# A change to a kernel

A Trainium2 kernel in Tile. Each change is traced through the code before it is run; then its result is given, and at the end why.

## The inputs

From the reference program:

~~~python
D_MODEL = 1024
BATCH = 1
SEQ = 256
DEPTH = 4
N_MIXERS = 3
HEAD_DIM = 64
PLE_DIM = 256
D_FF = 4 * D_MODEL
NORM_EPS = 1e-6
NEG_INF = -1e30
Q_BLOCK = 128
REL_BUCKETS = 32
REL_MAX_DIST = 128
REL_HEADS = D_MODEL // HEAD_DIM
DA_HEADS = D_MODEL // (2 * HEAD_DIM)
DA_IN = 3 * D_MODEL
NSA_HEADS = D_MODEL // HEAD_DIM
NSA_KV_GROUPS = 4
NSA_GROUP_SIZE = NSA_HEADS // NSA_KV_GROUPS
NSA_CMP_LEN = 32
NSA_CMP_STRIDE = 16
NSA_CMP_HIDDEN = 256
NSA_SEL_LEN = 64
NSA_TOP_N = 16
NSA_WINDOW = 512
NSA_Q_CHUNK = 64
NSA_FORCE_SCORE = 1e4
NSA_KV_DIM = NSA_KV_GROUPS * HEAD_DIM
NSA_IN = NSA_HEADS * HEAD_DIM + 6 * NSA_KV_DIM + 3 * NSA_HEADS
FOX_HEADS = D_MODEL // HEAD_DIM
FOX_IN = 3 * D_MODEL + FOX_HEADS
N_DA = (DEPTH + 2) // 3
N_NSA = (DEPTH + 1) // 3
N_FOX = DEPTH // 3
kernel_name = 'hybrid_diff_nsa_fox_trunk'
_drawn_inputs = setup_inputs
def setup_inputs(seed: int = 0) -> dict:
    key = jax.random.key(seed)
    ks = list(jax.random.split(key, 24))
    def nrm(i, shape, scale):
        return jax.random.normal(ks[i], shape, jnp.float32) * scale
    D = D_MODEL
    return {
        'x': nrm(0, (BATCH, SEQ, D), 1.0),
        'p': nrm(1, (DEPTH, BATCH, SEQ, PLE_DIM), 1.0),
        'rel_bias': nrm(2, (REL_BUCKETS, REL_HEADS), 0.5),
        'norm_g': 1.0 + nrm(3, (DEPTH, 4, D), 0.02),
        'mlp_w1': nrm(4, (DEPTH, D, D_FF), D ** -0.5),
        'mlp_w2': nrm(5, (DEPTH, D_FF, D), D_FF ** -0.5),
        'ple_w': nrm(6, (DEPTH, PLE_DIM, D), PLE_DIM ** -0.5),
        'ple_gate_w': nrm(7, (DEPTH, D, D), D ** -0.5),
        'da_w_in': nrm(8, (N_DA, D, DA_IN), D ** -0.5),
        'da_lambda': nrm(9, (N_DA, 4, HEAD_DIM), 0.1),
        'da_subln': 1.0 + nrm(10, (N_DA, 2 * HEAD_DIM), 0.02),
        'da_w_out': nrm(11, (N_DA, D, D), D ** -0.5),
        'nsa_w_in': nrm(12, (N_NSA, D, NSA_IN), D ** -0.5),
        'nsa_cmp_pe': nrm(13, (N_NSA, 2, NSA_CMP_LEN, HEAD_DIM), 0.1),
        'nsa_cmp_w1': nrm(14, (N_NSA, 2, NSA_CMP_LEN * HEAD_DIM, NSA_CMP_HIDDEN), (NSA_CMP_LEN * HEAD_DIM) ** -0.5),
        'nsa_cmp_w2': nrm(15, (N_NSA, 2, NSA_CMP_HIDDEN, HEAD_DIM), NSA_CMP_HIDDEN ** -0.5),
        'nsa_w_out': nrm(16, (N_NSA, D, D), D ** -0.5),
        'fox_w_in': nrm(17, (N_FOX, D, FOX_IN), D ** -0.5),
        'fox_b_f': 3.0 + nrm(18, (N_FOX, FOX_HEADS), 1.0),
        'fox_w_out': nrm(19, (N_FOX, D, D), D ** -0.5),
    }
def setup_inputs(seed=0):
    import zlib
    import numpy as np
    out = dict(_drawn_inputs(seed))
    spreads = {}
    factors = {}
    for name, (base, spread) in spreads.items():
        noise = np.random.default_rng([zlib.crc32(name.encode()), seed]).standard_normal(out[name].shape)
        drawn = base * np.exp(spread * noise) if base else spread * noise
        out[name] = __import__('jax').numpy.asarray(drawn.astype(out[name].dtype))
    for name, factor in factors.items():
        out[name] = (out[name] * factor).astype(out[name].dtype)
    return out
~~~

## The kernel

This version passes the check below. Parts that the changes do not touch are left out, as marked.

~~~python
import math
from contextlib import ExitStack
import numpy as np
import concourse.bass as bass
import concourse.tile as tile
from concourse import mybir
from concourse.masks import make_identity
from concourse._compat import with_exitstack
F32 = mybir.dt.float32
F32R = mybir.dt.float32r
BF16 = mybir.dt.bfloat16
AF = mybir.ActivationFunctionType
ALU = mybir.AluOpType
AX = mybir.AxisListType
P = 128
D = 1024
S = 256
DEPTH = 4
KD = D // P
HD = 64
NH = 16
FF = 4096
PLE = 256
EPS = 1e-6
BIG = 1.0e30
NCMP = 15
NSHIFT = 23
NRAW = 5
QS = "aaaaaaaaaaa"
PACC = {0: 1, 1: 1, 2: 1, 3: 1}
PCB = 2
CW = 2
FILL = {-2: 'q0.c.p.q0.c', 1: 'p.g', 2: 'd0.q1.s01.d1', 3: 's00', 4: 't00.q1', 5: 's10.p.s11', 6: 'p', 7: 't01', 11: 't11.t10.O', 16: 'p'}
NORM = {0: 1, 1: 2, 2: 3, 3: 3}
MEP = 1
BANKS = dict(acc=('acc', 4), pj=('pj', 2), wk=('wk', 2))
MIXS = {0: {'v': 3, 'o': 2, 'd': 0, 'g': 0}, 1: {'v': 6, 'o': 2, 'd': 8, 'g': 1}, 2: {'v': 3, 'o': 6, 'd': 1, 'g': 0}, 3: {'v': 6, 'o': 2, 'd': 0, 'g': 0}}
LAG = {0: {'o': ((0, 0), (13, 13)), 'd': ((6, 6), (10, 10)), 'g': ((0, 0), (0, 1)), 'u': ((7,), (5,)), 'i': ((0,), (2,))}, 1: {'o': ((10, 10), (12, 12)), 'd': ((9, 9), (10, 10)), 'g': ((0, 0), (0, 0)), 'u': ((6,), (6,)), 'i': ((13,), (1,))}, 2: {'o': ((10, 11), (12, 12)), 'd': ((10, 10), (7, 7)), 'g': ((0, 0), (9, 9)), 'u': ((7,), (6,)), 'i': ((0,), (1,))}, 3: {'o': ((0, 0), (13, 13)), 'd': ((6, 6), (14, 14)), 'g': ((0, 0), (0, 0)), 'u': ((7,), (5,)), 'i': ((0,), (0,))}}
ST_N = 4
ST_W = 11
TAIL = [0, 512, 768, 1024]
OPJ = {0: 1, 1: 0, 2: 1, 3: 1}
ORDN = [(0, 0, 0), (0, 0, 1), (0, 1, 0), (0, 0, 2), (0, 1, 1), (0, 0, 3), (0, 1, 2), (0, 1, 3), (1, 1, 0), (1, 1, 1), (1, 0, 0), (1, 1, 2), (1, 1, 3), (1, 0, 1), (1, 0, 2), (1, 0, 3)]
DP = {0: 1, 1: 3, 2: 2, 3: 1}
ES, S4 = 0, 9
NSPLIT = 8
SD = "q0.k0.00.q1.k1.01.10.11.q2.k2.20.21.p.q3.k3.30.p.31"
SEQ = {0: 'K0.Q0.Q1.k0.q0.K1.00.k1.q1.K2.01.Q2.k2.10.q2.20.p.11.21.q3.K3.k3.p.p.p.30.31.O.O.O', 2: 'k1.q2.Q0.q1.q0.10.k0.p.11.k3.q3.00.01.k2.p.20.p.30.21.p.31', 3: 'K0.Q0.Q1.k0.q0.K1.q1.00.k1.K2.01.Q2.k2.10.q2.20.p.11.21.q3.p.k3.p.p.30.31.O.O.O'}
def rel_bucket(dist):
    n = np.maximum(dist, 0)
    nf = np.maximum(n, 1).astype(np.float64)
    large = 16 + np.floor(np.log(nf / 16) / math.log(8) * 16 + 1e-9).astype(np.int64)
    large = np.minimum(large, 31)
    return np.where(n < 16, n, large)
def bucket_table():
    t = np.zeros((33, 512), np.float32)
    v = np.arange(512)
    t[rel_bucket(v - 256), v] = -1.0
    t[32, v] = (v < 256).astype(np.float32)
    return t
def shape_consts():
    i = np.arange(P)
    c = np.zeros((P, 2 * P + 1), np.float32)
    c[:, 0:P] = i[:, None] <= i[None, :]
    c[:, P : 2 * P] = np.where(i[None, :] > i[:, None], BIG, 0.0)
    c[:, 2 * P] = i >= 31
    return c
def backwards(v):
    *rest, (step, n) = [list(z) for z in v.ap]
    return bass.AP(tensor=v.tensor, offset=v.offset + step * (n - 1), ap=[*rest, [-step, n]])
class Trunk:
    def __init__(self, ctx, tc, a):
        self.tc, self.nc, self.a = tc, tc.nc, a
        self.sb = ctx.enter_context(tc.tile_pool(name="sb", bufs=1))
        self.ps = ctx.enter_context(tc.tile_pool(name="ps", bufs=1, space=bass.MemoryType.PSUM))
        self.dr = ctx.enter_context(tc.tile_pool(name="dr", bufs=1, space=bass.MemoryType.DRAM))
        self.n = 0
        self.dq = dict(s=self.nc.sync, g=self.nc.gpsimd, a=self.nc.scalar)
    def t(self, shape, tag, bufs=1, dt=F32):
        self.n += 1
        return self.sb.tile(shape, dt, tag=tag, bufs=bufs, name=f"{tag}_{self.n}")
    def bank(self, tag):
        self.n += 1
        tag, bufs = BANKS[tag]
        return self.ps.tile([P, 512], F32, tag=tag, bufs=bufs, name=f"{tag}_{self.n}")
    def acc(self):
        return [self.bank("acc") for _ in range(2)]
    def wk(self):
        return self.bank("wk")
    def cpsum(self):
        return self.wk() if CW == 0 else self.pj() if CW == 1 else self.bank("acc")
    def pj(self):
        return self.bank("pj")
    def big(self):
        z = self.t([P, 2, KD, S], "big", 2, F32R)
        return z[:, 0], z[:, 1], z
    def s4(self, shape, dt=F32):
        return self.t(shape, "s4", S4, dt)
    def m2(self, shape, dt=F32):
        return self.t(shape, "m2", 5, dt)
    def small(self, shape):
        return self.t(shape, "small", 20)
    def es(self, shape):
        return self.t(shape, "es", ES) if ES else self.s4(shape)
    def mid_r(self, shape):
        return self.t(shape, "mid", 6, F32R)
    def mid(self, shape):
        return self.t(shape, "mid", 6)
    def raw(self, src, shape):
        w = self.t([P] + shape, "raw", NRAW)
        dst = w if len(shape) == 2 else w.rearrange("p (k g) r d -> p k (g r d)", g=2)
        self.last_raw = self.nc.sync.dma_start(dst, src)
        return w
    def split(self, w, shape):
        wh = self.t([P] + shape, "wh", NSPLIT, F32R)
# ... lines 116 to 126 left out
    def unit(self, src, k0, nk, c0, nc):
        v = src[k0 * P : (k0 + nk) * P, c0 : c0 + nc].rearrange("(c p) n -> p c n", p=P)
        return self.split(self.raw(v, [nk, nc]), [nk, nc])
    def panel(self, src, c0, nc, nk, early=()):
        us = list(early)
        us += [self.unit(src, k, min(nk, KD - k), c0, nc) for k in range(len(us) * nk, KD, nk)]
        return [tuple(z[:, k % nk, :] for z in us[k // nk]) for k in range(KD)]
    def three(self, out, l, r, first, last):
        mm = self.nc.tensor.matmul
        mm(out, l[0], r[0], start=first, stop=False)
        mm(out, l[1], r[0], start=False, stop=False)
        self.mms.append(mm(out, l[0], r[1], start=False, stop=last))
        self.tick()
    def pair(self, out, l, aT, k, first, last):
        mm = self.nc.tensor.matmul
        a = self.both(aT, k)[0]
        mm(out.rearrange("p (z n) -> p z n", z=2), l[0], aT[2][:, :, k, :], start=first, stop=False)
        mm(out[:, :S], l[1], a, start=False, stop=last)
        self.tick()
    def tick(self):
        for e in self.queue:
            e[0] -= 1
        while self.queue and self.queue[0][0] <= 0:
            _, _, fn = self.queue.pop(0)
            fn(True)
    def later(self, n, key, fn):
        if n == 0:
            fn()
        else:
            assert all(e[0] <= n for e in self.queue)
            self.queue.append([n, key, fn])
    def flush(self, keys):
        while any(e[1] in keys for e in self.queue):
            self.queue.pop(0)[2]()
    def tok(self, aT, k, t):
        if self.queue:
            self.flush([(id(aT[0]), t)])
        return tuple(z[:, k, t * P : (t + 1) * P] for z in aT[:2])
    def both(self, aT, k):
        if self.queue:
            self.flush([(id(aT[0]), t) for t in range(2)])
        return aT[0][:, k, :], aT[1][:, k, :]
    def rms(self, src, n_over_cols=1.0 / 32.0):
        nc = self.nc
        junk = self.m2([P, D], BF16)
        ms = self.small([P, 1])
        nc.scalar.activation(junk, src, AF.Square, scale=n_over_cols, accum_out=ms)
        return ms
    def rpow(self, ms, n):
        nc = self.nc
        me = self.small([P, n])
        r = self.small([P, n])
        nc.gpsimd.tensor_scalar(me, ms, EPS, 1.0, op0=ALU.add, op1=ALU.mult)
        nc.gpsimd.tensor_tensor(r, me, self.nhalf[:, :n], op=ALU.pow)
        return r
    def rms_kept(self, t, ms):
        me, r = [self.t([P, 1], z, 4) for z in ("me", "r")]
        self.nc.gpsimd.tensor_scalar(me, ms[0], ms[1], EPS, op0=ALU.add, op1=ALU.add)
        self.nc.gpsimd.tensor_tensor(r, me, self.nhalf[:, :1], op=ALU.pow)
        self.norm[t] = me, r
        return r
    def g_row(self, i, k):
        g = self.t([P, D], "g", 2)
        self.nc.sync.dma_start(g, self.a["norm_g"][i, k : k + 1, :].to_broadcast([P, D]))
        return g
    def transpose_split(self, src, hi, lo, t, scale=None, n=KD, c0=0, lag=()):
        for b in range(0, n, 4):
            fn = lambda pin=False, b=b: self.transpose_split_(src, hi, lo, t, scale, n, c0, b, pin)
            self.later(lag[b // 4] if lag else 0, (id(hi), t), fn)
    def transpose_split_(self, src, hi, lo, t, scale, n, c0, b, pin):
        nc = self.nc
        for b in (b,):
# ... lines 199 to 207 left out
            if scale is None:
                nc.scalar.activation(oh, pv, AF.Copy)
                nc.vector.tensor_tensor(ol, pv, oh.bitcast(F32), op=ALU.subtract)
            else:
                nc.scalar.activation(oh, pv, AF.Copy, scale=scale)
                nc.vector.scalar_tensor_tensor(ol, pv, scale, oh.bitcast(F32), op0=ALU.mult, op1=ALU.subtract)
    def rms_halves(self, halves, scale=1.0 / 32.0):
        nc = self.nc
        ms = self.small([P, 2])
        for n, v in enumerate(halves):
            junk = self.t([P, 512], "junk", 1, BF16)
            nc.scalar.activation(junk, v, AF.Square, scale=scale, accum_out=ms[:, n : n + 1])
            yield
        me, r = self.small([P, 1]), self.small([P, 1])
        (nc.gpsimd if MEP else nc.vector).tensor_scalar(me, ms[:, 0:1], ms[:, 1:2], EPS, op0=ALU.add, op1=ALU.add)
        nc.gpsimd.tensor_tensor(r, me, self.nhalf[:, :1], op=ALU.pow)
        yield r
    def half(self, v, n):
        return v[:, n * 512 : (n + 1) * 512]
    def prenorm(self, t, g, hT, lag=()):
# ... lines 228 to 232 left out
        for n in range(2):
            v = self.half(xn, n)
            if NORM[self.i] == 1 or NORM[self.i] == 3 and n:
                nc.vector.tensor_scalar(v, v, r, None, op0=ALU.mult)
            else:
                nc.scalar.activation(v, v, AF.Copy, scale=r)
        self.transpose_split(xn, hT[0], hT[1], t, lag=lag)
# ... lines 240 to 244 left out
        def half(n):
            nc.vector.scalar_tensor_tensor(self.half(xn, n), self.half(x, n), r, self.half(g, n), op0=ALU.mult, op1=ALU.mult)
# ... lines 247 to 249 left out
        m2 = self.small([P, 1])
        nc.vector.tensor_scalar(m2, ms, EPS, None, op0=ALU.add)
# ... lines 252 to 255 left out
    def after(self, *ops):
        s = ExitStack()
        for z in ops:
            s.enter_context(self.tc.issue_after(z.ins))
        return s
    def start_g(self):
# ... lines 262 to 267 left out
        for n in range(ST_W):
            z = nc.tensor.matmul(pw, self.zero, self.zero[:, 0:1].to_broadcast([P, 512]), start=True, stop=True)
        pt = self.wk()
        with self.after(z):
# ... lines 272 to 275 left out
    def start_half(self, t, n, gc, hT):
# ... lines 277 to 286 left out
        ops = [
            nc.vector.tensor_tensor(z, pt.rearrange("p (c q) -> p c q", q=P), gc[:, ks].unsqueeze(2).to_broadcast([P, 4, P]), op=ALU.mult),
            nc.scalar.activation(oh, z, AF.Copy),
            nc.vector.tensor_tensor(ol, z, oh.bitcast(F32), op=ALU.subtract),
        ]
        return ops[1:]
    def start_late(self, gc, hT):
        with self.tc.high_priority(), self.after(self.mms[7], *self.splits[3]):
            for n in range(2):
                ops = self.start_half(1, n, gc, hT)
        with self.after(*ops):
            self.cor[1] = self.rms_kept(1, (self.rms(self.x[1]), 0.0))
            self.cor_row()
    def postnorm(self, t, y, g, f=None, then=lambda n: None):
        nc = self.nc
        x = self.x[t]
        d = self.s4([P, D])
        z = self.rms_halves(y) if f is None else self.rms_halves(y, f[:, 0:1])
        for n in range(2):
            next(z)
            if f is None:
                nc.vector.tensor_tensor(self.half(d, n), y[n], self.half(g, n), op=ALU.mult)
            else:
                nc.vector.scalar_tensor_tensor(self.half(d, n), y[n], f[:, 1:2], self.half(g, n), op0=ALU.mult, op1=ALU.mult)
        r = next(z)
        for n in range(2):
            nc.vector.scalar_tensor_tensor(self.half(x, n), self.half(d, n), r, self.half(x, n), op0=ALU.mult, op1=ALU.add)
            then(n)
    def lin_a(self, src, c0, aT, done, mix, pj=False, cuts=None, early=()):
        w = self.panel(src, c0, D, 1, early)
        for t in range(2):
            y = [self.pj(), self.pj()] if pj and t == 0 else self.acc()
            at = [self.tok(aT, k, t) for k in range(KD)]
            if cuts and t == 1:
                for c, e in zip(cuts, cuts[1:]):
                    for k in range(KD):
                        self.three(y[c // 512][:, c % 512 : c % 512 + e - c], at[k], (w[k][0][:, c:e], w[k][1][:, c:e]), k == 0, k == KD - 1)
            else:
                self.mul_a(y, at, w, True, mix)
            done(t, y)
    def mul_a(self, y, a, w, first, mix):
        K = len(a)
        last = mix is not None
        m = max(0, K - mix) if last else K
        for k, n in [(k, n) for k in range(m) for n in range(2)] + [(k, n) for n in range(2) for k in range(m, K)]:
            ns = slice(n * 512, (n + 1) * 512)
            self.three(y[n], a[k], (w[k][0][:, ns], w[k][1][:, ns]), first and k == 0, last and k == K - 1)
    def lin_b(self, src, c0, hT, w=None):
        if w is None:
            w = self.panel(src, c0, 256, 4)
        o = self.pj()
        for b in range(2):
            bs = slice(b * P, (b + 1) * P)
            for k in range(KD):
                self.three(
                    o[:, b * S : (b + 1) * S], (w[k][0][:, bs], w[k][1][:, bs]), self.both(hT, k), k == 0, k == KD - 1,
                )
        return o
    def lin_w(self, src, c0, hT):
        w = self.panel(src, c0, 256, 4)
        for b in range(2):
            bs = slice(b * P, (b + 1) * P)
            o = self.pj()
            for k in range(KD):
                self.pair(o, (w[k][0][:, bs], w[k][1][:, bs]), hT, k, k == 0, k == KD - 1)
            yield o
    def consts(self):
        nc, a = self.nc, self.a
        self.ident = self.t([P, P], "ident")
        make_identity(nc, self.ident)
        self.nhalf = self.t([P, 16], "nhalf")
        nc.gpsimd.memset(self.nhalf, -0.5)
        self.zero = self.t([P, P], "zero", 1, BF16)
        nc.gpsimd.memset(self.zero, 0.0)
        self.row = None
    def bias_start(self):
        nc, a = self.nc, self.a
        oh = self.m2([33, 512])
        self.dq["a"].dma_start(oh, a["buckets"])
        tab = self.small([33, NH])
        nc.gpsimd.memset(tab, BIG)
        self.dq["a"].dma_start(tab[0:32, :], a["rel_bias"])
        return oh, tab
    def bias_rows(self):
        nc, a = self.nc, self.a
        oh, tab = self.table
        pr = self.wk()
        nc.tensor.matmul(pr[:NH, :], tab, oh, start=True, stop=True)
        rs = self.m2([NH, 512])
        nc.vector.tensor_copy(rs, pr[:NH, :])
        self.row = self.dr.tile([NH, 512], F32, tag="row", name="row")
        self.dq[QS[0]].dma_start(self.row, rs)
    def bias_blocks(self, cb):
        nc = self.nc
        rows = self.mid([120, 2, P])
        pb = self.wk()
        for z in range(2):
            src = bass.AP(tensor=self.row.tensor, offset=self.row.offset + 129 + 8 * z * 512, ap=[[512, 8], [16, NCMP], [1, P]])
            self.dq[QS[2]].dma_start(rows[:, z, :], src)
            nc.tensor.transpose(pb[:, z * 120 : (z + 1) * 120], rows[:, z, :], self.ident[:120, :120])
        nc.gpsimd.memset(cb, BIG)
        pv = pb[:, : NH * NCMP].rearrange("p (h n) -> p h n", n=NCMP)
        nc.vector.tensor_copy(cb[:, :, 0:NCMP], backwards(pv))
    def bias_load(self, h0):
        nb = self.t([P, 4, S], "nb", 2)
        src = bass.AP(tensor=self.row.tensor, offset=self.row.offset + 512 * h0 + 129, ap=[[1, P], [512, 4], [1, S]])
        self.dq[QS[3]].dma_start(nb, src)
        return nb
    def soft(self, e, sc, n, bias, m=None, s=None):
        nc = self.nc
        if m is None:
            m, s = self.small([P, n]), self.small([P, n])
        for b in range(n):
            nc.vector.tensor_tensor_reduce(
                out=e[:, b, :], in0=sc(b), in1=bias(b), scale=1.0, scalar=3.0e38, op0=ALU.add, op1=ALU.min, accum_out=m[:, b : b + 1],
            )
        for b in range(n):
            nc.scalar.activation(e[:, b, :], e[:, b, :], AF.Exp, bias=m[:, b : b + 1], scale=-1.0, accum_out=s[:, b : b + 1])
        return s
    def evac(self, dst, o, scale=1.0):
        nc = self.nc
        ov = o.rearrange("p (a b) -> p a b", a=2)
        if self.cor:
            rb = self.rb.unsqueeze(1).to_broadcast([P, 2, S])
            nc.vector.scalar_tensor_tensor(dst, ov, scale, rb, op0=ALU.mult, op1=ALU.mult)
        else:
            nc.scalar.activation(dst, ov, AF.Copy, scale=scale)
    def cor_row(self):
        nc = self.nc
        ones = self.mid([P, P])
        nc.gpsimd.memset(ones, 1.0)
        pt = self.wk()
        for t in range(2):
            dg = self.mid([P, P])
            nc.vector.tensor_scalar(dg, self.ident, self.cor[t], None, op0=ALU.mult)
            nc.tensor.matmul(pt[:, t * P : (t + 1) * P], ones, dg, start=True, stop=True)
        self.rb = self.t([P, S], "rb")
        nc.vector.tensor_copy(self.rb, pt[:, :S])
    def v_proj(self, src, c0, hT, between=None):
        vs = []
        def done(t, y):
            v = self.s4([P, D])
            for n in range(2):
                self.nc.scalar.activation(self.half(v, n), y[n], AF.Copy, scale=self.cor.get(t, 1.0))
            vs.append(v)
            if t == 0 and between is not None:
                between()
        self.lin_a(src, c0, hT, done, MIXS[self.i]["v"], early=self.early)
        self.early = []
        return vs
    def diff(self, i, ia, hT):
        nc, a = self.nc, self.a
        w_in = a["da_w_in"][ia]
        def between():
            if self.late is not None:
                self.late()
                self.late = None
            if self.row is None:
                self.bias_rows()
        vs = self.v_proj(w_in, 2 * D, hT, between)
        lam_init = 0.8 - 0.6 * math.exp(-0.3 * i)
        with self.after(self.splits[-1][1]):
            lf = self.mid([P, 4, HD])
            nc.sync.dma_start(lf.rearrange("p a b -> p (a b)"), a["da_lambda"][ia].rearrange("a b -> (a b)").unsqueeze(0).to_broadcast([P, 4 * HD]))
            gs = self.small([P, 1])
            nc.sync.dma_start(gs, a["da_subln"][ia].unsqueeze(1))
            gsl = self.small([P, 1])
            nc.vector.tensor_scalar(gsl, gs, 1.0 - lam_init, None, op0=ALU.mult)
            ll = self.mid([P, HD])
            ld = self.small([P, 2])
            for k in range(2):
# ... lines 458 to 463 left out
        def item(u, t, q, k, shared):
# ... lines 465 to 467 left out
            nk = t + 1
            w = nk * P
            sc = self.scores(q, k, slice(t * P, (t + 1) * P), w)
            es, ss = self.es([P, 2, 2, w]), []
            for c in range(2):
                ss.append(self.soft(es[:, c], lambda b: sc[c][:, b * w : (b + 1) * w], 2, lambda b: backwards(nb[:, 2 * b + c, :w])))
            for _ in range(DP[i]): yield
            rs = [self.small([P, 2]) for _ in range(2)]
            for c in range(2):
                nc.vector.reciprocal(rs[c], ss[c])
            lw = self.small([P, 2])
            nc.vector.scalar_tensor_tensor(lw, ss[0], nlam, rs[1], op0=ALU.mult, op1=ALU.mult)
            pt = self.wk()
            for hh in range(2):
                nc.vector.scalar_tensor_tensor(
                    es[:, 0, hh, :], es[:, 1, hh, :], lw[:, hh : hh + 1], es[:, 0, hh, :], op0=ALU.mult, op1=ALU.add,
                )
                for kb in range(nk):
                    z = (hh * nk + kb) * P
                    nc.tensor.transpose(pt[:, z : z + P], es[:, 0, hh, kb * P : (kb + 1) * P], self.ident)
            at = self.m2([P, 2, nk, P])
            nc.scalar.activation(at.rearrange("p a b c -> p (a b c)"), pt[:, : 2 * w], AF.Copy)
            po = self.wk()
            for hh in range(2):
                h = 2 * u + hh
                for kb in range(nk):
                    nc.tensor.matmul(
                        po[:, hh * P : (hh + 1) * P], at[:, hh, kb, :], vs[kb][:, h * P : (h + 1) * P],
                        start=kb == 0, stop=kb == nk - 1,
                    )
            o = self.mid([P, 2, P])
            nc.vector.tensor_tensor(o, po[:, :S].rearrange("p (a b) -> p a b", a=2), rs[0].unsqueeze(2).to_broadcast([P, 2, P]), op=ALU.mult)
            ms = self.small([P, 2])
            oj = self.mid([P, P])
            for hh in range(2):
                nc.vector.scalar_tensor_tensor(oj, o[:, hh, :], 1.0 / P, o[:, hh, :], op0=ALU.mult, op1=ALU.mult, accum_out=ms[:, hh : hh + 1])
            r = self.rpow(ms, 2)
            yield
            on = self.mid([P, 2, P])
            nc.vector.tensor_tensor(on, o, r.unsqueeze(2).to_broadcast([P, 2, P]), op=ALU.mult)
            self.transpose_split(on.rearrange("p a b -> p (a b)"), oT[0], oT[1], t, scale=gsl, n=2, c0=2 * u, lag=LAG[self.i]["i"][t] if u == 3 else ())
        self.heads(w_in, self.w_out, hT, item, SEQ[i])
        return oT
    def scores(self, q, k, qs, w):
        sc = self.acc()
        for hh in range(2):
            for c in range(2):
                cs = slice(c * HD, (c + 1) * HD)
                self.nc.tensor.matmul(sc[c][:, hh * w : (hh + 1) * w], q[cs, hh, qs], k[cs, hh, :w], start=True, stop=True)
        return sc
    def pipeline(self, items):
        live = []
        for it in items:
            live.append(it)
            live = [g for g in live if next(g, self) is not self]
        while live:
            live = [g for g in live if next(g, self) is not self]
    def heads(self, w_in, w_out, hT, item, seq):
        qk, ws = {}, {}
        shared = {u: {} for u in range(4)}
        def items():
            for z in seq.replace(".", " ").split():
                if z[0] in "qkQK":
                    u, w = int(z[1]), "qk".index(z[0].lower())
                    if (w, u) not in ws:
                        ws[w, u] = self.panel(w_in, w * D + 256 * u, 256, 4)
                    if z[0] in "QK":
                        continue
                    if u not in qk:
                        qk[u] = self.s4([P, 2, 2, S])
                    self.evac(qk[u][:, w], self.lin_b(w_in, w * D + 256 * u, hT, ws[w, u]), 1.0 if w else -0.125)
                elif z == "O":
                    self.early.append(self.unit(w_out, len(self.early), 1, 0, D))
                elif z == "p":
                    next(self.ple)
                else:
                    u, t = int(z[0]), int(z[1])
                    yield item(u, t, qk[u][:, 0], qk[u][:, 1], shared[u])
        self.pipeline(items())
    def fox(self, i, hT):
        nc, a = self.nc, self.a
        w_in = a["fox_w_in"][0]
        wf = self.m2([P, KD, NH])
        nc.sync.dma_start(wf, w_in[:, 3 * D :].rearrange("(c p) n -> p c n", p=P))
        tris = self.mid([P, 2, P])
        nc.sync.dma_start(tris, a["consts"][:, 0 : 2 * P].rearrange("p (a b) -> p a b", a=2))
        triu, tri_big = tris[:, 0, :], tris[:, 1, :]
        ones = self.mid([P, P])
        nc.gpsimd.memset(ones, 1.0)
        bf = self.small([NH, 1])
        nc.sync.dma_start(bf, a["fox_b_f"][0].unsqueeze(1))
        wfh, wfl = self.mid_r([P, KD, NH]), self.mid_r([P, KD, NH])
        nc.scalar.activation(wfh, wf, AF.Copy)
        nc.vector.tensor_tensor(wfl, wf, wfh.bitcast(F32), op=ALU.subtract)
        lf = self.small([P, 2, NH])
        def forget():
            pf = self.pj()
            for k in range(KD):
                self.three(pf[:NH, :S], (wfh[:, k, :], wfl[:, k, :]), self.both(hT, k), k == 0, k == KD - 1)
            z = self.mid([NH, S])
            nc.vector.tensor_scalar(z, pf[:NH, :S], bf, None, op0=ALU.add)
# ... lines 569 to 576 left out
            nc.vector.tensor_copy(lf.rearrange("p a b -> p (a b)"), pl[:, : 2 * NH])
        vs = self.v_proj(w_in, 2 * D, hT, forget)
        pc = self.wk()
        nc.tensor.matmul(pc[:NH, 0:P], lf[:, 0, :], triu, start=True, stop=True)
        nc.tensor.matmul(pc[:NH, P:S], lf[:, 0, :], ones, start=True, stop=False)
        nc.tensor.matmul(pc[:NH, P:S], lf[:, 1, :], triu, start=False, stop=True)
        cs = self.mid([NH, S])
        nc.vector.tensor_copy(cs, pc[:NH, :S])
        crow = self.dr.tile([NH, S], F32, tag="crow", name="crow")
        self.dq[QS[4]].dma_start(crow, cs)
        oT = self.big()
        def item(u, t, q, k, shared):
            if t == 0:
                c1 = shared["c1"] = self.t([P, 4, S], "nb", 2)
                src = bass.AP(tensor=crow.tensor, offset=crow.offset + 4 * u * S, ap=[[0, P], [1, 4 * S]])
                self.dq[QS[5]].dma_start(c1.rearrange("p a b -> p (a b)"), src)
                tri = tri_big.unsqueeze(1).to_broadcast([P, 4, P])
                cb = self.m2([P, 4, P])
                nc.vector.tensor_tensor(cb, c1[:, :, 0:P], tri, op=ALU.add)
                nc.vector.tensor_tensor(c1[:, :, P:S], c1[:, :, P:S], tri, op=ALU.add)
            else:
                cb = shared["c1"]
            nk = t + 1
# ... lines 600 to 606 left out
            for c in range(2):
# ... lines 608 to 610 left out
                for hh in range(2):
                    nc.vector.tensor_scalar(es[:, c, hh, :], es[:, c, hh, :], r[:, hh : hh + 1], None, op0=ALU.mult)
                    for kb in range(nk):
                        z = (hh * nk + kb) * P
                        nc.tensor.transpose(pt[:, z : z + P], es[:, c, hh, kb * P : (kb + 1) * P], self.ident)
                at = self.m2([P, 2, nk, P])
                nc.scalar.activation(at.rearrange("p a b c -> p (a b c)"), pt[:, : 2 * w], AF.Copy)
                for hh in range(2):
                    h = 4 * u + 2 * hh + c
                    for kb in range(nk):
                        nc.tensor.matmul(
                            po[c * HD : (c + 1) * HD, hh * P : (hh + 1) * P], vs[kb][:, h * HD : (h + 1) * HD], at[:, hh, kb, :],
                            start=kb == 0, stop=kb == nk - 1,
                        )
            self.split_out(po[:, :S].rearrange("p (a b) -> p a b", a=2), oT, 2 * u, 2, t)
        self.heads(w_in, self.w_out, hT, item, SEQ[2])
        return oT
    def split_out(self, o, oT, c0, n, t):
        oh, ol = [z[:, c0 : c0 + n, t * P : (t + 1) * P] for z in oT[:2]]
        self.nc.scalar.activation(oh, o, AF.Copy)
        self.nc.vector.tensor_tensor(ol, o, oh.bitcast(F32), op=ALU.subtract)
    def compress_blocks(self, kind, kT):
        nc, a = self.nc, self.a
        pe = self.mid([NH, P])
        nc.sync.dma_start(pe, a["nsa_cmp_pe"][0, kind].rearrange("(j l) d -> j (l d)", l=2))
        pp = self.wk()
        nc.tensor.transpose(pp[:, :NH], pe, self.ident[:NH, :NH])
        peT = self.small([P, NH])
        nc.vector.tensor_copy(peT, pp[:, :NH])
        k2 = self.s4([P, 4, S])
        for l in range(2):
            for z in range(2):
                self.dq[QS[10]].dma_start(k2[l * HD : (l + 1) * HD, z::2, 0 : S - l], kT[z * HD : (z + 1) * HD, :, l:S])
        blk = self.s4([P, 16, 4, 16])
        nc.gpsimd.memset(blk[:, :, :, NCMP:16], 0.0)
        for g in range(4):
            st = k2[:, g, 0:1]
            src = bass.AP(tensor=st.tensor, offset=st.offset, ap=[st.ap[0], [2, 16], [16, NCMP]])
            nc.vector.tensor_tensor(blk[:, :, g, 0:NCMP], src, peT.unsqueeze(2).to_broadcast([P, 16, NCMP]), op=ALU.add)
        return blk
    def compress_up(self, blks, ph):
        ws = {}
        for j in range(16):
            for kind in range(2):
# ... lines 655 to 657 left out
                self.nc.tensor.matmul(
                    ph[kind * HD : (kind + 1) * HD, :256], blks[kind][:, j, :, :].rearrange("p g n -> p (g n)"), ws[kind][:, j % 4, :],
                    start=j == 0, stop=j == 15,
                )
# ... lines 662 to 681 left out
    def compress_down(self, kind, hid, kc):
        nc, a = self.nc, self.a
        w2 = self.mid([P, 2, 2, HD])
        for z in range(2 - kind):
            nc.sync.dma_start(w2[:, :, z, :], a["nsa_cmp_w2"][0, kind].rearrange("(c p) d -> p c d", p=P))
        po = self.wk()
        for c in range(2):
            hv = hid[:, c, 4 * kind : 4 * kind + 4, :].rearrange("p g n -> p (g n)")
            if kind == 0:
                nc.tensor.matmul(po[:, :P], w2[:, c, :, :].rearrange("p z d -> p (z d)"), hv, start=c == 0, stop=c == 1)
            else:
                nc.tensor.matmul(po[:, :HD], hv, w2[:, c, 0, :], start=c == 0, stop=c == 1)
        if kind == 0:
            nc.gpsimd.memset(kc, 0.0)
            kv, pv = [v.rearrange("p (a g n) -> p a g n", a=2, g=2) for v in (kc, po[:, :P])]
            for g2 in range(2):
                rows = slice(g2 * HD, (g2 + 1) * HD)
                nc.vector.tensor_copy(kv[rows, :, g2, :], pv[rows, :, g2, :])
        else:
            nc.gpsimd.memset(kc, 0.0)
            for g in range(4):
                gs = slice(32 * g, 32 * g + 32)
                nc.vector.tensor_copy(kc[gs, g, :], po[gs, :HD])
    def nsa(self, i, hT):
        nc, a = self.nc, self.a
        w_in = a["nsa_w_in"][0]
        C0 = NH * HD
        if self.row is None:
            self.bias_rows()
# ... lines 711 to 720 left out
        va = self.s4([P, 2, 2, 256])
        vs = [va[:, 0], va[:, 1]]
        w_vs = self.panel(w_in, C0 + 768, 256, 4)
        w_vw = self.panel(w_in, C0 + 1280, 304, 3)
        w_kv = self.panel(w_in, C0, 512, 2)
        kvT = self.s4([P, 4, S])
        for t in range(2):
            y = self.acc()
            for k in range(KD):
                self.three(y[0][:, :256], self.tok(hT, k, t), w_vs[k], k == 0, k == KD - 1)
            for k in range(KD):
                self.three(y[1][:, :304], self.tok(hT, k, t), w_vw[k], k == 0, k == KD - 1)
            for z in range(2):
                nc.scalar.activation(vs[t][:, z], y[z][:, :256], AF.Copy)
            nc.vector.tensor_copy(gp[:, t, :], y[1][:, 256:304])
            o = self.pj()
            for k in range(KD):
                self.three(o, self.tok(hT, k, t), w_kv[k], k == 0, k == KD - 1)
            kv = self.m2([P, 512])
            nc.scalar.activation(kv, o, AF.Copy)
            pt = self.wk()
            for c in range(4):
                nc.tensor.transpose(pt[:, c * P : (c + 1) * P], kv[:, c * P : (c + 1) * P], self.ident)
            nc.scalar.activation(kvT[:, :, t * P : (t + 1) * P], pt.rearrange("p (c q) -> p c q", q=P), AF.Copy)
        nc.scalar.activation(gv, gv, AF.Exp, scale=-1.0)
        nc.vector.tensor_scalar(gv, gv, 1.0, None, op0=ALU.add)
        nc.vector.reciprocal(gv, gv)
        nc.vector.tensor_scalar(gate[:, 0, :, 0], gate[:, 0, :, 0], row, None, op0=ALU.mult)
        def fill(n):
            for z in FILL.get(n, "").replace(".", " ").split():
                if z[0] == "c":
                    if "ph" not in cmp:
                        cmp["ph"] = self.cpsum()
                        cmp["up"] = self.compress_up(blks, cmp["ph"])
                    next(cmp["up"])
                elif z[0] == "g":
                    cmp["hid"] = self.compress_gelu(cmp["ph"])
                elif z[0] == "d":
                    self.compress_down(int(z[1]), cmp["hid"], (kcT, vcd)[int(z[1])])
                elif z[0] == "s":
                    soft2[z[1:]] = cmp_soft(int(z[1]), int(z[2]), qt[int(z[1])])
                    next(soft2[z[1:]])
                elif z[0] == "t":
                    next(soft2[z[1:]])
                    soft2[z[1:]] = None
                elif z[0] == "q":
                    next(qs[int(z[1])])
                elif z[0] == "p":
                    next(self.ple)
                elif z[0] == "Q":
                    q_load(int(z[1]))
                elif z[0] == "O":
                    self.early.append(self.unit(self.w_out, len(self.early), 1, 0, D))
            if n > 0:
                for ap, t in last:
                    if (ap, t) in po4 and soft2.get(f"{ap}{t}", 1) is None and n >= last[ap, t] + DP[i]:
                        finish(ap, t)
        qt, po4, soft2 = {}, {}, {}
        last = {(z[0], z[1]): n + 1 for n, z in enumerate(ORDN)}
        cmp = {}
        blks = [self.compress_blocks(kind, kvT[:, 2 * kind : 2 * kind + 2, :]) for kind in range(2)]
        oT = self.big()
        q_ws = {}
        def q_load(ap):
            if ap in q_ws:
                return
            src = w_in[:, 512 * ap : 512 * ap + 512].rearrange("(c p) n -> p c n", p=P)
            us = q_ws[ap] = []
            for k in range(0, KD, 2):
                w = self.raw(src[:, k : k + 2, :], [4, 4, HD])
                us.append(self.split(w.rearrange("p k r d -> p r k d"), [4, 4, HD]))
        def q_pair(ap):
            q_load(ap)
            us = q_ws[ap]
            q = qt[ap] = self.s4([P, 4, S])
            for r2 in range(2):
                o = self.pj()
                for rr in range(2):
                    r = 2 * r2 + rr
                    for k in range(KD):
                        st = [z[:, r, 2 * (k % 2) : 2 * (k % 2) + 2, :].rearrange("p g d -> p (g d)") for z in us[k // 2]]
                        self.three(o[:, rr * S : (rr + 1) * S], st, self.both(hT, k), k == 0, k == KD - 1)
                nc.scalar.activation(q[:, 2 * r2 : 2 * r2 + 2, :].rearrange("p a b -> p (a b)"), o, AF.Copy, scale=-0.125)
                yield
        qs = [q_pair(ap) for ap in range(2)]
        pcT = self.s4([P, 2, 4, P])
        def cmp_soft(ap, t, qt):
            qs = slice(t * P, (t + 1) * P)
            v = self.mid([P, 8, NCMP])
            sc = self.wk()
            sv = sc[:, :S].rearrange("p (r g n) -> p r g n", r=4, g=2)
            for r in range(4):
                nc.tensor.matmul(sc[:, r * 64 : (r + 1) * 64], qt[:, r, qs], kcT[:, 64 * ap : 64 * ap + 64], start=True, stop=True)
            for g2 in range(2):
                g = 2 * ap + g2
                nc.vector.tensor_tensor(
                    v[:, 4 * g2 : 4 * g2 + 4, :], sv[:, :, g2, :NCMP], ncb[:, 4 * g : 4 * g + 4, 8 * (1 - t) : 8 * (1 - t) + NCMP], op=ALU.add,
                )
            m = self.small([P, 8])
            nc.vector.tensor_reduce(m, v, axis=AX.X, op=ALU.min)
            nc.vector.tensor_tensor(v, v, m.unsqueeze(2).to_broadcast([P, 8, NCMP]), op=ALU.subtract)
            nc.scalar.activation(v, v, AF.Exp, scale=-1.0)
            s = self.small([P, 8])
            nc.vector.tensor_reduce(s, v, axis=AX.X, op=ALU.add)
            nc.vector.reciprocal(s, s)
            nc.vector.tensor_tensor(s, s, gate[:, t, 8 * ap : 8 * ap + 8, 0], op=ALU.mult)
            pc = self.t([P, 4, 2, 32], "pc", PCB)
            nc.gpsimd.memset(pc, 0.0)
            for g2 in range(2):
                nc.vector.tensor_tensor(
                    pc[:, :, g2, 0:NCMP], v[:, 4 * g2 : 4 * g2 + 4, :], s[:, 4 * g2 : 4 * g2 + 4].unsqueeze(2).to_broadcast([P, 4, NCMP]), op=ALU.mult,
                )
            yield
            pt = self.wk()
            for r in range(4):
                nc.tensor.transpose(pt[0:HD, r * P : (r + 1) * P], pc[:, r, :, :].rearrange("p g n -> p (g n)"), self.ident)
            nc.scalar.activation(pcT[ap * HD : (ap + 1) * HD, t].rearrange("p a b -> p (a b)"), pt[0:HD, :], AF.Copy)
            yield
        fill(-4)
        ksw = self.s4([P, 2, 2, S])
        for z, c in ((0, 512), (1, 1024)):
            o = self.lin_b(w_in, C0 + c, hT)
            nc.scalar.activation(ksw[:, :, z, :], o.rearrange("p (a b) -> p a b", a=2), AF.Copy)
            fill(z - 3)
        def item(ap, t, j, qt, nbs):
            nk = t + 1
            w = nk * P
            qs = slice(t * P, (t + 1) * P)
            sc = self.acc()
            es = self.es([P, 2, 2, w])
            m, s = self.small([P, 4]), self.small([P, 4])
            rows = (j, j ^ 1)
            for g2, r in enumerate(rows):
                hs = slice(g2 * HD, (g2 + 1) * HD)
                nc.tensor.matmul(sc[g2][:, : 2 * w].rearrange("p (z k) -> p z k", z=2), qt[hs, r, qs], ksw[hs, ap, :, :w], start=True, stop=True)
            for g2, r in enumerate(rows):
                zs = slice(2 * g2, 2 * g2 + 2)
                self.soft(es[:, g2], lambda b: sc[g2][:, b * w : (b + 1) * w], 2, lambda b: backwards(nbs[g2][:, r, :w]), m[:, zs], s[:, zs])
            for _ in range(DP[i]): yield
            rs = self.small([P, 2, 2])
            nc.vector.reciprocal(rs.rearrange("p a b -> p (a b)"), s)
            h0, h1 = 8 * ap + rows[0], 8 * ap + 4 + rows[1]
            nc.vector.tensor_tensor(rs, rs, gate[:, t, h0 : h1 + 1 : h1 - h0, 1:3], op=ALU.mult)
            if (ap, t) not in po4:
                po4[ap, t] = self.pj()
                nc.tensor.matmul(po4[ap, t], self.zero[0:1, :], self.zero[0:1, 0:1].to_broadcast([1, 512]), start=True, stop=False)
            ats = []
            for g2 in range(2):
                e = es[:, g2]
                pt = self.wk()
                for z in range(2):
                    nc.vector.tensor_scalar(e[:, z, :], e[:, z, :], rs[:, g2, z : z + 1], None, op0=ALU.mult)
                    for kb in range(nk):
                        zz = (z * nk + kb) * P
                        nc.tensor.transpose(pt[:, zz : zz + P], e[:, z, kb * P : (kb + 1) * P], self.ident)
                at = self.m2([P, 2, nk, P])
                nc.scalar.activation(at.rearrange("p a b c -> p (a b c)"), pt[:, : 2 * w], AF.Copy)
                ats.append(at)
            for z in range(2):
                for kb in range(nk):
                    for g2, r in enumerate(rows):
                        g = 2 * ap + g2
                        ov = po4[ap, t][(r % 2) * HD : (r % 2 + 1) * HD, (2 * g2 + r // 2) * P : (2 * g2 + r // 2 + 1) * P]
                        nc.tensor.matmul(ov, vs[kb][:, z, g * HD : (g + 1) * HD], ats[g2][:, z, kb, :], start=False, stop=False)
        def finish(ap, t):
            rows = slice(ap * HD, (ap + 1) * HD)
            for g2 in range(2):
                for r in range(4):
                    ov = po4[ap, t][(r % 2) * HD : (r % 2 + 1) * HD, (2 * g2 + r // 2) * P : (2 * g2 + r // 2 + 1) * P]
                    nc.tensor.matmul(ov, vcd[rows, 2 * ap + g2, :], pcT[rows, t, r, :], start=False, stop=g2 == 1 and r > 1)
            self.split_out(po4.pop((ap, t)).rearrange("p (a b) -> p a b", a=4), oT, 4 * ap, 4, t)
        def fin():
            for _ in range(DP[i] - 1):
                yield
            fill(100)
            yield
        def items():
            n = 0
            nbs = {}
            fill(-1)
            for ap, t, j in ORDN:
                if ap not in nbs:
                    nbs[ap] = [self.bias_load(8 * ap + 4 * g2) for g2 in range(2)]
                yield item(ap, t, j, qt[ap], nbs[ap])
                n += 1
                fill(n)
            yield fin()
        self.pipeline(items())
        return oT
    def mlp(self, i, hT, done):
        nc, a = self.nc, self.a
        w1, w2 = a["mlp_w1"][i], a["mlp_w2"][i]
        NG = FF // 512
        ys = [None, None]
        def up(gi):
            h = (self.s4([P, 4, S], F32R), self.s4([P, 4, S], F32R))
            for b in range(2):
                z = self.m2([P, 512])
                for c, o in enumerate(self.lin_w(w1, 512 * gi + 256 * b, hT)):
                    zc = z[:, c * S : (c + 1) * S]
                    nc.scalar.activation(zc, o[:, S:], AF.Copy)
                    nc.vector.tensor_tensor(zc, zc, o[:, :S], op=ALU.add)
                q = self.m2([P, 512])
                nc.vector.scalar_tensor_tensor(q, z, 0.0, z, op0=ALU.max, op1=ALU.mult)
                hv = [v[:, 2 * b : 2 * b + 2, :].rearrange("p a b -> p (a b)") for v in h]
                nc.scalar.activation(hv[0], q, AF.Copy)
                nc.vector.tensor_tensor(hv[1], q, hv[0].bitcast(F32), op=ALU.subtract)
            return h
        def up_tok(gis):
            h, w = {}, {}
            for gi in gis:
                h[gi] = (self.s4([P, 4, S], F32R), self.s4([P, 4, S], F32R))
                w[gi] = self.panel(w1, 512 * gi, 512, 2)
            for t in range(2):
                for gi in gis:
                    o = self.pj()
                    for k in range(KD):
                        self.three(o, self.tok(hT, k, t), w[gi][k], k == 0, k == KD - 1)
# ... lines 939 to 943 left out
        def down(gs):
            for gi, h in gs:
                ws[gi] = [self.unit(w2, 4 * gi + k, 1, 0, D) for k in range(4)]
            for t in range(2):
# ... lines 948 to 950 left out
                self.mul_a(
                    ys[t], [self.tok(h, k, t) for gi, h, k in ks], [[z[:, 0, :] for z in ws[gi][k]] for gi, h, k in ks],
                    gs[0][0] == 0, MIXS[self.i]["d"] if gs[-1][0] == NG - 1 else None,
                )
                if gs[-1][0] == NG - 1:
# ... lines 956 to 962 left out
    def ple_proj(self, i, early):
# ... lines 964 to 973 left out
        for t in range(2):
            pp = self.t([P, D], "pp", 2)
            self.pps.append(pp)
            for n in range(2):
                y = self.pj() if not PACC[i] else self.bank("acc")
                ns = slice(n * 512, (n + 1) * 512)
                for k in range(2):
# ... lines 981 to 983 left out
    def ple_gate(self, i, xT, pps, done, out=None):
        nc = self.nc
        cuts = TAIL if out is not None else None
        def fin(t, y):
            s = self.s4([P, D])
            cs = cuts if cuts and t == 1 else [0, 512, 1024]
            for c, e in zip(cs, cs[1:]):
                sn, xn = s[:, c:e], self.x[t][:, c:e]
                nc.scalar.activation(sn, y[c // 512][:, c % 512 : c % 512 + e - c], AF.Sigmoid)
                nc.vector.tensor_tensor(sn, sn, pps[t][:, c:e], op=ALU.mult)
                nc.vector.tensor_tensor(xn, xn, sn, op=ALU.add)
                if out is not None:
                    nc.sync.dma_start(out[t * P : (t + 1) * P, c:e], xn)
            if out is None:
                done(t)
        self.lin_a(self.a["ple_gate_w"][i], 0, xT, fin, MIXS[self.i]["g"], cuts=cuts)
    def run(self, layers):
# ... lines 1001 to 1021 left out
        for li, i in enumerate(layers):
# ... lines 1023 to 1029 left out
            elif kind == 1:
                oT = self.nsa(i, hT)
            else:
                oT = self.fox(i, hT)
            with self.after(self.last_raw):
                g1, g2 = self.g_row(i, 1), self.g_row(i, 2)
            hT = self.big()
            def mixed(t, y):
                z = self.midnorm(t, g2, hT, LAG[self.i]["o"][t])
                self.postnorm(t, y, g1, then=next(z))
                next(z, None)
# ... lines 1041 to 1044 left out
            def fed(t, y):
                self.postnorm(t, y, g3, self.fac[t])
                self.transpose_split(self.x[t], xT[0], xT[1], t, lag=LAG[self.i]["d"][t])
            self.mlp(i, hT, fed)
            last = li == len(layers) - 1
            if not last:
                hT = self.big()
                g0 = self.g_row(layers[li + 1], 0)
            self.ple_gate(i, xT, self.pps, lambda t: self.prenorm(t, g0, hT, LAG[self.i]["g"][t]), a["out"][0] if last else None)
@with_exitstack
def trunk_kernel(ctx: ExitStack, tc: tile.TileContext, a: dict, layers=range(DEPTH)):
    Trunk(ctx, tc, a).run(list(layers))
_INS = [
# ... lines 1058 to 1062 left out
def kernel(**inputs):
    import concourse.bacc as _bacc
    from concourse.bass_utils import run_bass_kernel_spmd as _run
    nc = _bacc.Bacc("TRN2", target_bir_lowering=False, num_devices=1)
    arrays, a = {}, {}
    given = {name: np.ascontiguousarray(inputs[name]) for name in _INS}
    given["buckets"] = bucket_table()
    given["consts"] = shape_consts()
    for name, v in given.items():
        arrays[f"in_{name}_dram"] = v
        a[name] = nc.dram_tensor(f"in_{name}_dram", v.shape, mybir.dt.from_np(v.dtype), kind="ExternalInput").ap()
    a["out"] = nc.dram_tensor("out_0_dram", (1, S, D), F32, kind="ExternalOutput").ap()
# ... lines 1075 to 1079 left out
~~~

## The check

Each version is built for the chip and then run in the instruction-level simulator with its race detector on. The run must end, and the outputs must be finite and agree with the reference within bounds. A version can fail by a data race, a semaphore race, a deadlock, NaN or inf, wrong values, a read of memory that it has not written, or a refusal by the build. The simulator fills memory that was never written with NaN and refuses most reads of bytes that still belong to an earlier tile. Tile gives a tile its slot at its first write; tiles of one tag take their slots in the order in which the code first writes them, while other ready work may be reordered; a deadlock over slots is found when the kernel is built.

## Change 1, to the kernel above

~~~diff
--- before.py
+++ after.py
@@ -515,6 +515,8 @@
                 cs = slice(c * HD, (c + 1) * HD)
                 self.nc.tensor.matmul(sc[c][:, hh * w : (hh + 1) * w], q[cs, hh, qs], k[cs, hh, :w], start=True, stop=True)
         return sc
+    def behind(self, a, b):
+        self.tc.add_manual_dep(a.ins, b.ins.name, mybir.DependencyInfo(mybir.DependencyClass.NoSync, mybir.DependencyReason.DATA), reason="clears the bank")
     def pipeline(self, items):
         live = []
         for it in items:
@@ -775,7 +777,7 @@
                 for ap, t in last:
                     if (ap, t) in po4 and soft2.get(f"{ap}{t}", 1) is None and n >= last[ap, t] + DP[i]:
                         finish(ap, t)
-        qt, po4, soft2 = {}, {}, {}
+        qt, po4, head, soft2 = {}, {}, {}, {}
         last = {(z[0], z[1]): n + 1 for n, z in enumerate(ORDN)}
         cmp = {}
         blks = [self.compress_blocks(kind, kvT[:, 2 * kind : 2 * kind + 2, :]) for kind in range(2)]
@@ -862,8 +864,7 @@
             h0, h1 = 8 * ap + rows[0], 8 * ap + 4 + rows[1]
             nc.vector.tensor_tensor(rs, rs, gate[:, t, h0 : h1 + 1 : h1 - h0, 1:3], op=ALU.mult)
             if (ap, t) not in po4:
-                po4[ap, t] = self.pj()
-                nc.tensor.matmul(po4[ap, t], self.zero[0:1, :], self.zero[0:1, 0:1].to_broadcast([1, 512]), start=True, stop=False)
+                po4[ap, t], head[ap, t] = self.pj(), {}
             ats = []
             for g2 in range(2):
                 e = es[:, g2]
@@ -881,7 +882,12 @@
                     for g2, r in enumerate(rows):
                         g = 2 * ap + g2
                         ov = po4[ap, t][(r % 2) * HD : (r % 2 + 1) * HD, (2 * g2 + r // 2) * P : (2 * g2 + r // 2 + 1) * P]
-                        nc.tensor.matmul(ov, vs[kb][:, z, g * HD : (g + 1) * HD], ats[g2][:, z, kb, :], start=False, stop=False)
+                        first = r % 2 not in head[ap, t]
+                        m = nc.tensor.matmul(ov, vs[kb][:, z, g * HD : (g + 1) * HD], ats[g2][:, z, kb, :], start=first, stop=False)
+                        if first:
+                            head[ap, t][r % 2] = m
+                        else:
+                            self.behind(head[ap, t][r % 2], m)
         def finish(ap, t):
             rows = slice(ap * HD, (ap + 1) * HD)
             for g2 in range(2):
~~~

### Trace

1. The hunks, in order.
- Hunk 1 adds `behind(a, b)`, which records a NoSync manual edge with `a.ins` as first argument and `b.ins.name` as second. It touches no buffer.
- Hunk 2 adds a dict `head` beside `po4`.
- Hunk 3 drops the zero matmul that wrote all 128 partitions × 512 columns of the "pj" bank with `start=True`. `head[ap, t]` becomes an empty dict.
- Hunk 4 gives `start=True` to the first matmul of each `r % 2` and ties each later one to it. It touches the same bank and columns, but no semaphore or pool size.

2. What did the removed matmul do? It cleared the written bits of the bank on four quadrants, wrote zeros and left every bit set, so all later `start=False` matmuls added onto zero. It also made the first write, which gave the tile its slot. Both jobs now fall to the heads.

3. The first trip is `ORDN[0] = (0, 0, 0)`: j=0, rows=(0, 1), t=0, nk=1.
- z=0, kb=0, g2=0, r=0: output partitions 0-63, columns 0-127, `first` true.
- z=0, kb=0, g2=1, r=1: output partitions 64-127, columns `(2+0)*128` = 256-383, `first` true.
- z=1 hits the same two outputs with `start=False` and adds.

The Trainium skill's PSUM page says that a first matmul clears the whole 2 KiB bank, but only on the quadrants it writes. Head 0 therefore clears quadrants 0 and 1, and head 1 clears quadrants 2 and 3. Neither wipes the other's partial sum, whichever issues first.

4. A middle trip is (0, 0, 1): rows=(1, 0).
- g2=0, r=1: partitions 64-127, columns 0-127, not first.
- g2=1, r=0: partitions 0-63, columns 256-383, not first.

The bits there were cleared by the heads, so z=0 overwrites and sets them, and z=1 adds. This is the page's idiom of one clearing matmul per bank and quadrant, with other groups in disjoint columns. For j=2, rows=(2, 3): r=2 takes partitions 0-63, columns 128-255, and r=3 takes partitions 64-127, columns 384-511. For j=3, rows=(3, 2): r=3 takes partitions 64-127, columns 128-255, and r=2 takes partitions 0-63, columns 384-511. All eight blocks of 64 × 128 are covered, so `split_out` reads no unwritten byte.

5. With t=1, nk=2: the order z, kb, g2 gives four writes per output in an item. Only the first of the (ap, t) for that half has `start=True`, because `head[ap, t]` outlives the item. The test `(ap, t) not in po4` holds once per pair: the pop comes in `finish`, after the pair's last item.

6. Does `finish` come after all items? DP[1]=3, so item L runs its second part in iteration L+3. `fill(L+3)` runs when `items()` resumes after that iteration, and the condition is `n >= last[ap, t] + DP[i]`. For L=16, `fin` enters at iteration 17, yields twice, and calls `fill(100)` in iteration 19, after item 16 in the live list. Each finishing matmul writes an `ov` already written by an item, so overlap orders it after that item's matmul, and through it after the head. No edge of its own is needed.

7. Could a later-column matmul be scheduled before its head? Its columns do not overlap the head's. A late head would clear its bits and lose a partial sum. This is what `self.behind(head[ap, t][r % 2], m)` guards. Since matmuls complete in program order, queue order suffices and NoSync is enough.

8. Does the edge point the right way? The call is `add_manual_dep(head.ins, m.ins.name, ...)`. The documented form is `from_inst, to_inst.name`, with the edge drawn at compile time to enforce an ordering. Read as "from, then to", it puts the head first. Read as "from depends on to", the head would wait on m, while the z=1 matmul in the head's own columns waits on the head by overlap. That would be a cycle and a build deadlock. The wording of `issue_after`, an edge to `ins` from each later instruction, leans toward the second reading. Against it, an edge whose far end is only a name and is drawn at compile time suits a later instruction that is looked up then. The printed lines do not settle this, and the Trainium skill does not say. It remains the open risk.

9. Do slots or tag order change? Between `self.pj()` and the first head the item writes only "wk" and "m2" tiles and its own `es` and `rs`. No other "pj" tile is written between and there is no yield. The order of first writes in tag "pj" is the same, and the bank count stays 2.

10. New names. `m` inside `item` earlier named the `small` tile. Its last use is `m[:, zs]` in `soft`, before the yields, and no lambda captures it. `head` is bound before any item starts. `.ins` is already used on returned instructions in `after`, and `mybir` is imported. Operand shapes are unchanged: 64 stationary columns and 128 moving columns.

11. PSUM neighbours: the reader of the bank is still `split_out`, which depends on the overlapping finishing matmuls. The two heads write different column tiles, and all accesses before that read are TensorE's. No race opens there.

12. Weighing: the accumulation arithmetic closes, since each half is cleared once, every block is overwritten once and then added to, and the read covers written blocks only. The riskiest new access is the clearing head, closed by `self.behind(head[ap, t][r % 2], m)` if the edge runs from first argument to second. If it runs the other way, the failure would be a deadlock at build. The forecast is a pass, with that deadlock as the main alternative.

Verdict before the run: it passes the check (chance of passing: 60 in 100).

### Result

The version deadlocked.

~~~text
DeadlockException: Deadlock detected!
Tile nb_933_4419 (needed by I-4420, InstDMACopy from kernel.py::393) is waiting for a slot of tag 'nb' of pool 'sb' (bufs=2); all of that tag's slots are held by nb_808_3882, nb_809_3884.
Tile wh_1045_4903 (needed by I-4905, InstActivation from kernel.py::118) is waiting for a slot of tag 'wh' of pool 'sb' (bufs=8); all of that tag's slots are held by wh_1042_4897, wh_816_3903, wh_819_3909, wh_835_3964, wh_838_3970, wh_841_3976, wh_844_3982, wh_968_4571.
Tile raw_1059_4931 (needed by I-4932, InstDMACopy from kernel.py::112) is waiting for a slot of tag 'raw' of pool 'sb' (bufs=5); all of that tag's slots are held by raw_1044_4901, raw_1047_4907, raw_1050_4913, raw_1053_4919, raw_1056_4925.
Tile g_1090_5103 (needed by I-5104, InstDMACopy from kernel.py::190) is waiting for a slot of tag 'g' of pool 'sb' (bufs=2); all of that tag's slots are held by g_1038_4890, g_1039_4892.
Tile pc_898_4275 (needed by I-4276, InstMemset from kernel.py::830) is waiting for a slot of tag 'pc' of pool 'sb' (bufs=2); all of that tag's slots are held by pc_852_4053, pc_892_4247.
Tile wk_895_4260 (needed by I-4261, InstMatmult from kernel.py::815) is waiting for a slot of tag 'wk' of pool 'ps' (bufs=2); all of that tag's slots are held by wk_881_4205, wk_889_4232.
Tile m2_882_4210 (needed by I-4211, InstActivation from kernel.py::878) is waiting for a slot of tag 'm2' of pool 'sb' (bufs=5); all of that tag's slots are held by m2_799_3796, m2_800_3797, m2_868_4111, m2_870_4118, m2_880_4203.
Tile acc_928_4404 (needed by I-4409, InstMatmult from kernel.py::857) is waiting for a slot of tag 'acc' of pool 'ps' (bufs=4); all of that tag's slots are held by acc_905_4309, acc_906_4310, acc_917_4354, acc_918_4355.
If the tiles on a line above must be live at the same time, raise bufs= for their tag or give some of them another tag.
  line 1081, in kernel: with tile.TileContext(nc) as tc:
~~~

## Trying a fix

Step 8 found this: `behind` makes the head wait for its later matmuls. The unrun heads keep `at` tiles unread, so m2_882 (InstActivation, kernel.py::878) finds all five "m2" slots held. The repair is to reverse the edge; `behind` is its one place and serves every call.

~~~diff
--- before.py
+++ after.py
@@ -517,5 +517,5 @@
         return sc
     def behind(self, a, b):
-        self.tc.add_manual_dep(a.ins, b.ins.name, mybir.DependencyInfo(mybir.DependencyClass.NoSync, mybir.DependencyReason.DATA), reason="clears the bank")
+        self.tc.add_manual_dep(b.ins, a.ins.name, mybir.DependencyInfo(mybir.DependencyClass.NoSync, mybir.DependencyReason.DATA), reason="clears the bank")
     def pipeline(self, items):
         live = []
~~~

Each later matmul now waits for the head traced before it, so the manual edges agree with the overlap edges and close no cycle. The clearing heads stay first in their halves, and no slot count changes. The remaining risks are a second edge between matmuls already ordered by overlap, and an accumulation fault that the deadlock hid. Steps 3 to 6 speak against the latter, so a pass is likely. Chance of passing: 90 in 100.

The patched version passed the check.

The run confirms that swapping the two arguments in `behind` ends the deadlock and keeps the accumulation correct in the simulator; the patched version was not run on a chip. The patch cures the fault, adds no wait that the change did not intend, and gives up no part of it. `behind` has one call site, and swapping the two arguments there would do the same. The run did not test whether the manual edge is needed at all.

## Why change 1 failed

The rule is that `add_manual_dep` makes its first argument wait for the instruction named second; the swap, the only difference between the deadlocked and the patched version, bears it out. The head so waited for the `z=1` matmul in its own columns, which by overlap waits for the head; the full slots in the message follow from that cycle. Before the change there was no manual edge; the zero matmul wrote all 512 columns on all partitions, so overlap alone put it ahead of every later matmul into the bank.

On a chip. The build stops while the instructions are being ordered, so no program exists and nothing reaches a chip.

The trace in hindsight. Step 8 found the right failure but left the direction open, and step 12 forecast a pass. Step 7 is wrong that `self.behind(head[ap, t][r % 2], m)` guards the order: as written it held the head back behind each later matmul.

The counterargument, that a bare name "suits a later instruction that is looked up then", carries no weight. Both matmuls exist when `behind` is called, so either name was available. The sibling call decides better: `self.tc.issue_after(z.ins)` adds an edge to `z` from each instruction that must come later, so an edge runs from the waiter to what it waits for. Applied to `from_inst, to_inst.name`, that makes `a`, the head, the waiter; the pass of the patched version agrees.

The arithmetic in steps 3 to 6 recounts correctly: disjoint quadrants for the two heads, eight blocks covered, and second parts three iterations after entry. Step 9 has a slip without effect: `rs` is written before `self.pj()` and is only read between that call and the first head.

To carry over. When a change adds `add_manual_dep`, establish which argument waits, then check whether the two instructions are already ordered, by overlapping accesses or through any other dependency: an edge against that order is a cycle at build.
